# A change to a kernel

A Trainium2 kernel in Tile. Each change is traced through the code before it is run; then its result is given, and at the end why.

## The inputs

From the reference program:

~~~python
D_MODEL = 1024
BATCH = 1
SEQ = 256
DEPTH = 1
N_HEADS = 8
HEAD_DIM = 128
ATTN_WIDTH = N_HEADS * HEAD_DIM
ROPE_THETA = 10000.0
IDX_HEADS = 8
IDX_DIM = 64
IDX_TOPK_MAX = 256
Q_BLOCK = 32
SGU_GROUPS = 8
SGU_WIDTH = 1024
SGU_GROUP_DIM = SGU_WIDTH // SGU_GROUPS
CHUNK = 128
N_GROUPS = 4
EXPERTS_PER_GROUP = 8
N_EXPERTS = N_GROUPS * EXPERTS_PER_GROUP
TOP_K_INNER = 2
D_EXPERT = 256
NORM_EPS = 1e-6
SPLIT_SIZES = (ATTN_WIDTH, ATTN_WIDTH, ATTN_WIDTH,
               IDX_HEADS * IDX_DIM, IDX_DIM, IDX_HEADS,
               SGU_WIDTH, SGU_WIDTH,
               D_MODEL, D_MODEL)
D_IN_PROJ = sum(SPLIT_SIZES)
HEAD_DIM_2 = 64
A_HEADS = 4
B_HEADS = 4
C_HEADS = 8
C_KV_HEADS = 2
A_W = A_HEADS * HEAD_DIM_2
B_W = B_HEADS * HEAD_DIM_2
C_QW = C_HEADS * HEAD_DIM_2
C_KVW = C_KV_HEADS * HEAD_DIM_2
N_BRANCH = 3
IN_SIZES = (A_W, A_W, A_W, B_W, B_W, B_W, B_HEADS, C_QW, C_KVW, C_KVW, D_MODEL, D_MODEL, D_MODEL)
IN_COLS = sum(IN_SIZES)
MOBA_BLOCK = 256
def setup_inputs(seed=0):
    out = dict(first_inputs(seed))
    for name, value in second_inputs(seed + 1).items():
        if name != "x":
            out[name + "_2"] = value
    return out
def setup_inputs(seed=0):
    import zlib
    import numpy as np
    out = dict(_drawn_inputs(seed))
    spreads = {}
    factors = {'sgu_norm_g': 2.796,
     'b_router_group': 4.862,
     'b_router_expert': 3.831,
     'ln1_2': 2.712,
     'sinks_2': 5.041,
     'conv_b_2': 3.824,
     'ln2_2': 3.273}
    for name, (base, spread) in spreads.items():
        noise = np.random.default_rng([zlib.crc32(name.encode()), seed]).standard_normal(out[name].shape)
        drawn = base * np.exp(spread * noise) if base else spread * noise
        out[name] = __import__('jax').numpy.asarray(drawn.astype(out[name].dtype))
    for name, factor in factors.items():
        out[name] = (out[name] * factor).astype(out[name].dtype)
    return out
~~~

## The kernel

This version passes the check below. Parts that the changes do not touch are left out, as marked.

~~~python
import math
from contextlib import ExitStack, contextmanager
from collections import deque
import numpy as np
import concourse.bass as bass
import concourse.tile as tile
from concourse import mybir
from concourse.masks import make_identity
F32 = mybir.dt.float32
F32R = mybir.dt.float32r
BF16 = mybir.dt.bfloat16
I32 = mybir.dt.int32
U32 = mybir.dt.uint32
AF = mybir.ActivationFunctionType
OP = mybir.AluOpType
AX = mybir.AxisListType
P = 128
S = 256
NT = 2
D = 1024
KD = 8
# ... lines 22 to 26 left out
UNIT = 1024
class Ring:
    def __init__(self, nc):
        self.nc = nc
        self.units = []
        self.free = deque()
# ... lines 33 to 40 stand in the diff
            self.free.append((pool, tag, width, last))
        self.pump()
    def pump(self):
        while self.free and self.nload < len(self.units):
            slot = self.free.popleft()
            pool, tag, width, last = slot
# ... lines 47 to 58 left out
    def take(self):
        i = self.ntake
        self.ntake += 1
        return self.live[i][0], i
    def done(self, i):
        _, slot, left = self.live.pop(i)
        left[0] -= 1
        if left[0] == 0:
            self.free.append(slot)
            self.pump()
# ... lines 69 to 73 left out
def _build(ctx, tc, nc, a, out):
    consts = ctx.enter_context(tc.tile_pool(name="consts", bufs=1))
    psum = ctx.enter_context(tc.tile_pool(name="psum", bufs=1, space=bass.MemoryType.PSUM))
    dram = ctx.enter_context(tc.tile_pool(name="dram", bufs=1, space=bass.MemoryType.DRAM))
    big = ctx.enter_context(tc.tile_pool(name="big", bufs=1))
    def mm(shape, name="mm"):
        return psum.tile(shape, F32, name=name, tag="mm", bufs=4)
    def sm(shape, name="sm"):
        return psum.tile(shape, F32, name=name, tag="sm", bufs=4)
    def blk(n, shape, name, dt=F32):
        return big.tile(shape, dt, name=name, tag=f"B{n}", bufs=1)
    ring = Ring(nc)
    ring.add(a["u_in0"], 1024, 4)
    n_kiwi = 1
    ring.add(a["u_kw"], 576, 1)
    ring.add(a["u_in"], 1024, 56)
    ring.add(a["u_wa"], 1024, 8)
    ring.add(a["u_wb"], 1024, 8)
    ring.add(a["u_wout"], 1024, 8)
# ... lines 93 to 100 stand in the diff
    ring.add(a["u_mlp"], 1024, 66)
    turn = [0]
    def split(wt, n):
        w = turn[0] % 3
# ... lines 105 to 111 stand in the diff
        return wh, wl
    def dense_a(xh, xl, pss, k0, nk, kt, c0, n, stride):
        wt, i = ring.take()
        wh, wl = split(wt, nk * stride)
        ring.done(i)
        order = [(kk, t) for kk in range(nk) for t in range(NT)]
        if k0 + nk == kt:
            order = [(kk, t) for t in range(NT) for kk in range(nk)]
        for kk, t in order:
            k = k0 + kk
            rh = wh[:, kk * stride + c0:kk * stride + c0 + n]
            rl = wl[:, kk * stride + c0:kk * stride + c0 + n]
            lh = xh[:, k, t * P:(t + 1) * P]
            ll = xl[:, k, t * P:(t + 1) * P]
            nc.tensor.matmul(pss[t], lh, rh, start=(k == 0), stop=False)
            nc.tensor.matmul(pss[t], lh, rl, start=False, stop=False)
            nc.tensor.matmul(pss[t], ll, rh, start=False, stop=(k == kt - 1))
        return wh, wl
    def mat_b(ps, xh, xl, wh, wl, c, k, kt, first=True):
        nc.tensor.matmul(ps, wh[:, c:c + P], xh[:, k, :], start=(k == 0 and first), stop=False, skip_group_check=True)
        nc.tensor.matmul(ps, wh[:, c:c + P], xl[:, k, :], start=False, stop=False, skip_group_check=True)
        nc.tensor.matmul(ps, wl[:, c:c + P], xh[:, k, :], start=False, stop=(k == kt - 1), skip_group_check=True)
    def hilo(hi, lo, src):
        nc.scalar.activation(hi, src, AF.Copy)
        nc.vector.tensor_tensor(lo, src, hi.bitcast(F32), op=OP.subtract)
    def evac_scaled(dst, ps, sc, eng):
        if eng:
            nc.vector.tensor_scalar(dst, ps, sc, None, op0=OP.mult)
        else:
            nc.scalar.activation(dst, ps, AF.Copy, scale=sc)
    def rms_scale(dst, ss):
        n = ss.shape[-1]
        ms = consts.tile([P, n], F32, name="ms", tag=f"ms{n}", bufs=2)
        nc.vector.tensor_scalar(ms, ss, 1.0 / D, EPS, op0=OP.mult, op1=OP.add)
        nc.gpsimd.tensor_tensor(dst, ms, mhalf[:, :n], op=OP.pow)
    h = big.tile([P, NT, D], F32, name="h", tag="h", bufs=1)
    p3s = ExitStack()
    p3 = p3s.enter_context(tc.tile_pool(name="p3", bufs=1, side="right"))
    g1s = ExitStack()
    gap = g1s.enter_context(tc.tile_pool(name="gap1", bufs=1))
    def bcast(src, n):
        return bass.AP(tensor=src.tensor, offset=0, ap=[[0, P], [1, n]])
    warm = consts.tile([P, P], BF16, name="warm")
# ... lines 155 to 160 stand in the diff
    for i in range(4):
        nc.sync.dma_start(xn[:, 2 * i:2 * i + 2, :], a["xT"][:, 2 * i:2 * i + 2, :])
        if i < 3:
            ring.add_slots(big, [f"a{i}"])
    PPO = a["ppo"]
    RO = a["rowso"]
    rows = consts.tile([P, a["rows"].shape[1]], F32, name="rows")
# ... lines 168 to 170 left out
    def row(name):
        o, n = RO[name]
        return rows[:, o:o + n]
    posi = consts.tile([P, NT], I32, name="posi")
# ... lines 175 to 178 left out
    ident = consts.tile([P, P], F32, name="ident")
    make_identity(nc, ident)
    mhalf = consts.tile([P, 4], F32, name="mhalf")
    nc.vector.memset(mhalf, -0.5)
    halfpi = consts.tile([P, 1], F32, name="halfpi")
    nc.vector.memset(halfpi, math.pi / 2)
    def keep_warm(n):
# ... lines 186 to 203 stand in the diff
        t1 = p3.tile([P, 512], F32, name="rt1", tag="rt1", bufs=2)
        t2 = p3.tile([P, 512], F32, name="rt2", tag="rt2", bufs=2)
        w = n * d
        cv = cost[:, t, ::st]
        sv = sin2[:, t, :, ::st]
        nc.vector.tensor_tensor(t1[:, :w].rearrange("p (g d) -> p g d", d=half),
                                ps.rearrange("p (g d) -> p g d", d=half),
                                cv[:, None, :].to_broadcast([P, 2 * n, half]), op=OP.mult)
        p4 = ps.rearrange("p (h two d) -> p h two d", two=2, d=half)
        o4 = t2[:, :w].rearrange("p (h two d) -> p h two d", two=2, d=half)
        for j in range(2):
            nc.vector.tensor_tensor(o4[:, :, j, :], p4[:, :, 1 - j, :],
                                    sv[:, j, :][:, None, :].to_broadcast([P, n, half]), op=OP.mult)
        nc.vector.tensor_tensor(dst, t1[:, :w], t2[:, :w], op=OP.add)
        if dst2 is not None:
            nc.vector.tensor_tensor(dst2, t1[:, :w], t2[:, :w], op=OP.add)
    qiT = p3.tile([P, 4, S], F32, name="qiT")
    kiT = p3.tile([P, S], F32, name="kiT")
    wi = p3.tile([P, NT, 8], F32, name="wi")
    def proj_chunk():
        pss = [mm([P, 512]) for _ in range(NT)]
        for u in range(4):
            dense_a(xh, xl, pss, 2 * u, 2, KD, 0, 512, 512)
        return pss
    def transpose_into(dst, src, n, eng):
        pt = sm([P, 4, P])
        for j in range(n):
            nc.tensor.transpose(pt[:, j, :], src[:, j * P:(j + 1) * P], ident)
        if eng == "a":
# ... lines 233 to 239 stand in the diff
    rs1 = consts.tile([P, NT], F32, name="rs1")
    nc.vector.tensor_copy(ss[:, :NT], pss1)
    rms_scale(rs1, ss[:, :NT])
    inv = row("inv")
    posf = consts.tile([P, NT], F32, name="posf")
    nc.vector.tensor_copy(posf, posi)
    ang = p3.tile([P, NT, 64], F32, name="ang")
    nfl = p3.tile([P, NT, 64], F32, name="nfl")
    sint = p3.tile([P, NT, 64], F32, name="sint")
    cost = p3.tile([P, NT, 64], F32, name="cost")
    sin2 = p3.tile([P, NT, 2, 64], F32, name="sin2")
# ... lines 251 to 253 left out
    nc.vector.tensor_scalar(nfl, nfl, MAGIC, None, op0=OP.subtract)
# ... lines 255 to 259 left out
    nc.vector.tensor_scalar(ang, ang, 3.1415925, -3.1415925, op0=OP.min, op1=OP.max)
    nc.scalar.activation(sint, ang, AF.Sin)
    nc.scalar.activation(ang, ang, AF.Abs)
    nc.scalar.activation(cost, ang, AF.Sin, bias=halfpi, scale=-1.0)
    for t in range(NT):
        r = rs1[:, t:t + 1]
# ... lines 266 to 311 stand in the diff
        for h0 in range(0, 8, per):
            pscore = sm([P, per, nk])
            base = (h0 // (2 * per)) * 2 * per + (h0 // per) % 2
            hs = [base + 2 * j for j in range(per)]
            for j, hh in enumerate(hs):
                b0 = 64 * (hh % 2)
                nc.tensor.matmul(pscore[:, j, :], qiT[b0:b0 + 64, hh // 2, t * P:(t + 1) * P],
                                 kiT[b0:b0 + 64, :nk], start=True, stop=True)
            rel = p3.tile([P, 512], F32, name="rel", tag="rel", bufs=2)
            nc.scalar.activation(rel, pscore.rearrange("p a b -> p (a b)"), AF.Relu)
            for j, hh in enumerate(hs):
                rv = rel[:, j * nk:(j + 1) * nk]
                if hh == 0:
                    nc.vector.tensor_scalar(acc[:, :nk], rv, wi[:, t, 0:1], None, op0=OP.mult)
                else:
                    nc.vector.scalar_tensor_tensor(acc[:, :nk], rv, wi[:, t, hh:hh + 1], acc[:, :nk],
                                                   op0=OP.mult, op1=OP.add)
        wk = [p3.tile([P, S], F32, name=f"wk{i}", tag=f"wk{i}", bufs=1) for i in range(2)]
        nc.gpsimd.affine_select(out=wk[0][:, :nk], in_=acc[:, :nk], pattern=[[-1, nk]], compare_op=OP.is_ge,
                                fill=-BIG, base=t * P, channel_multiplier=1)
        for r in range(8):
            m8 = p3.tile([P, 8], F32, name="m8", tag="m8", bufs=2)
            nc.vector.max(out=m8, in_=wk[r % 2][:, :nk])
            nc.vector.match_replace(out=wk[(r + 1) % 2][:, :nk], in_to_replace=m8, in_values=wk[r % 2][:, :nk],
                                    imm_value=-2 * BIG)
        nc.vector.tensor_scalar(wk[1][:, :nk], wk[0][:, :nk], -1.5 * BIG, BIG, op0=OP.is_lt, op1=OP.mult)
# ... lines 338 to 347 stand in the diff
        lg = pool.tile([P, S], F32, name="lg", tag="lg", bufs=3)
        st = pool.tile([P, 4], F32, name="st", tag="st", bufs=6)
        nc.vector.tensor_tensor_reduce(lg[:, :nk], ps, bias_ap, -scale, init, OP.add, OP.min, st[:, 0:1])
        pr = pool.tile([P, S], F32, name="pr", tag="pr", bufs=3)
        nc.scalar.activation(pr[:, :nk], lg[:, :nk], AF.Exp, bias=st[:, 0:1], scale=-1.0, accum_out=st[:, 1:2])
        if sink is not None:
            nc.scalar.activation(st[:, 2:3], sink, AF.Exp, bias=st[:, 0:1])
            nc.vector.tensor_tensor(st[:, 1:2], st[:, 1:2], st[:, 2:3], op=OP.add)
        nc.vector.reciprocal(st[:, 3:4], st[:, 1:2])
# ... lines 357 to 392 stand in the diff
    ws = blk(0, [P, 2, D], "ws")
    wsT = ws[:, 0].rearrange("p (g s) -> p g s", g=8)
    sgug = ws[:, 1]
    nc.gpsimd.dma_start(wsT, a["wsT"])
    nc.gpsimd.dma_start(sgug, bcast(a["sgu_g"], D))
    nc.gpsimd.affine_select(out=wsT, in_=wsT, pattern=[[0, 8], [1, P]], compare_op=OP.is_ge, fill=0.0,
                            base=0, channel_multiplier=-1)
    ysh = blk(3, [P, 8, S], "ysh", F32R)
    ysl = blk(4, [P, 8, S], "ysl", F32R)
    bsg = ppv("sgu_b")
    def gating(t):
        bst = p2.tile([P, 2, 6], F32, name="bst", tag="bst", bufs=2)
        mv = p2.tile([P, 4], F32, name="mv", tag="mv", bufs=2)
        for c in range(2):
            nc.vector.bn_stats(out=bst[:, c, :], in_=sv[:, t, c * 512:(c + 1) * 512])
# ... lines 408 to 410 left out
        nc.vector.tensor_scalar(sv[:, t, :], sv[:, t, :], mv[:, 0:1], mv[:, 3:4], op0=OP.subtract, op1=OP.mult)
        nc.gpsimd.tensor_tensor(sv[:, t, :], sv[:, t, :], sgug, op=OP.mult)
        for c in range(2):
            pm = sm([P, 4, P])
            for g in range(4):
                gg = 4 * c + g
                nc.tensor.matmul(pm[:, g, :], wsT[:, gg, :], sv[:, t, gg * P:(gg + 1) * P], start=True, stop=True)
            for g in range(4):
                gg = 4 * c + g
                nc.vector.scalar_tensor_tensor(su[:, t, gg * P:(gg + 1) * P], pm[:, g, :], bsg[:, gg:gg + 1],
                                               su[:, t, gg * P:(gg + 1) * P], op0=OP.add, op1=OP.mult)
            pt = sm([P, 4, P])
            for g in range(4):
                gg = 4 * c + g
                nc.tensor.transpose(pt[:, g, :], su[:, t, gg * P:(gg + 1) * P], ident)
            hilo(ysh[:, 4 * c:4 * c + 4, t * P:(t + 1) * P], ysl[:, 4 * c:4 * c + 4, t * P:(t + 1) * P], pt)
    ga = gap.tile([P, NT, D], F32, name="ga")
    gb = gap.tile([P, NT, D], F32, name="gb")
    for i, dst in enumerate((ga, gb)):
        for c in range(2):
            pss = proj_chunk()
            for t in range(NT):
                nc.scalar.activation(dst[:, t, c * 512:(c + 1) * 512], pss[t], AF.Sigmoid, scale=rs1[:, t:t + 1])
# ... lines 434 to 436 left out
    for c in range(2):
        pss = [mm([P, 512]) for _ in range(NT)]
        for u in range(4):
            dense_a(ysh, ysl, pss, 2 * u, 2, KD, 0, 512, 512)
# ... lines 441 to 447 left out
    mTh = blk(1, [P, 8, S], "mTh", F32R)
    mTl = blk(2, [P, 8, S], "mTl", F32R)
    for c in range(2):
        pss = [mm([P, 512]) for _ in range(NT)]
        for u in range(4):
            dense_a(yTh, yTl, pss, 2 * u, 2, KD, 0, 512, 512)
        for t in range(NT):
# ... lines 455 to 457 left out
            pt = sm([P, 4, P])
# ... lines 459 to 480 left out
    def to_router(c):
        for k in range(4 * c, 4 * c + 4):
            pt = sm([P, NT, P])
# ... lines 484 to 496 left out
        pss = [mm([P, 512]) for _ in range(NT)]
# ... lines 498 to 601 left out
    m3 = m3s.enter_context(tc.tile_pool(name="m3", bufs=1, reuse_waits="tile"))
# ... lines 603 to 619 left out
    def beyond():
# ... lines 621 to 623 left out
        with tc.If(most > 32):
# ... lines 625 to 630 left out
            with tc.For_i(0, nw, 1):
                nc.vector.tensor_scalar(cgw, cgw, 32.0, None, op0=OP.subtract)
                for e in range(32):
# ... lines 634 to 646 left out
                    sl = m3.tile([32, 256], F32, name="sl", tag="sl", bufs=1)
                    gated_unit(sl, ph, rs)
                    pt = sm([P, 2, 32])
# ... lines 650 to 653 left out
                    for hf in range(2):
                        nc.sync.dma_start(w, a["u_exp"][24 * q + 16 + 4 * hf + j])
                        py = sm([32, 512])
# ... lines 657 to 664 left out
    def to_block2(c):
# ... lines 666 to 668 left out
        for k in range(4 * c, 4 * c + 4):
            if k % 2 == 0:
                pts = sm([P, 2, S])
            pt = pts[:, k % 2, :]
# ... lines 673 to 679 left out
    for q in range(8):
        if q == 7:
# ... lines 682 to 685 left out
            for k in range(0, KD, 4):
                for j in range(k, k + 4):
                    nc.vector.tensor_scalar(gfd[:, j, :], ident, ppv("gf")[:, j:j + 1], None, op0=OP.mult)
                pb = sm([P, 4, P])
# ... lines 690 to 713 left out
        sl = m3.tile([P, 256], F32, name="sl", tag="sl", bufs=1)
        gated_unit(sl, ph, rs)
        pt = sm([P, 2, P])
# ... lines 717 to 720 left out
        for hf in range(2):
            us = [ring.take() for _ in range(4)]
            py = sm([P, 512])
            for kk in range(2):
                for j in range(4):
                    nc.tensor.matmul(py[32 * j:32 * j + 32, :], at[:, kk, 32 * j:32 * j + 32],
                                     us[j][0][:, kk * 512:(kk + 1) * 512], start=(kk == 0), stop=(kk == 1),
                                     tile_position=(0, 32 * j))
            for _, i in us:
                ring.done(i)
            y = m3.tile([P, 512], F32, name="y", tag="y", bufs=1)
            if hf:
                nc.vector.tensor_scalar(y, py, gs, None, op0=OP.mult)
            else:
                nc.scalar.activation(y, py, AF.Copy, scale=gs)
            if q == 7 and hf == 1:
                uh = blk(1, [P, KD, S], "uh", F32R)
                ul = blk(2, [P, KD, S], "ul", F32R)
# ... lines 739 to 747 left out
    d1 = d1s.enter_context(tc.tile_pool(name="d1", bufs=1, side="right", reuse_waits="tile"))
# ... lines 749 to 751 left out
    cband = d1.tile([P, S], F32, name="cband")
    nc.vector.memset(cband, 0.0)
    nc.gpsimd.affine_select(out=cband, in_=cband, pattern=[[-1, S]], compare_op=OP.is_ge, fill=-BIG,
                            base=P, channel_multiplier=1)
    ssd = consts.tile([P, 2 * NT], F32, name="ssd")
    for t in range(NT):
        scr = blk(3 + t, [P, D], "scr")
        nc.scalar.activation(scr, h[:, t, :], AF.Square, accum_out=ssd[:, t:t + 1])
        nc.vector.tensor_tensor(x2[:, t, :], h[:, t, :], gfrow, op=OP.mult)
        scr = blk(3 + t, [P, D], "scr")
        nc.scalar.activation(scr, x2[:, t, :], AF.Square, accum_out=ssd[:, NT + t:NT + t + 1])
    ra = consts.tile([P, 3, NT], F32, name="ra")
# ... lines 764 to 768 left out
    rr = ra[:, 2, :]
    for t in range(NT):
        nc.vector.tensor_scalar(x2[:, t, :], x2[:, t, :], ra[:, 0, t:t + 1], None, op0=OP.mult)
    dg = d1.tile([P, S], F32, name="dg2")
    for t in range(NT):
        nc.vector.tensor_scalar(dg[:, t * P:(t + 1) * P], ident, rr[:, t:t + 1], None, op0=OP.mult)
    prb = sm([P, S])
    nc.tensor.matmul(prb, one2, dg, start=True, stop=True)
    rb = d1.tile([P, S], F32, name="rb")
    rbq = d1.tile([P, S], F32, name="rbq")
    nc.scalar.activation(rb, prb, AF.Copy)
# ... lines 780 to 793 stand in the diff
    qa, ka, qb, kb = (qk[:, i] for i in range(4))
    qcv = blk(5, [P, 2, 4, S], "qcv")
# ... lines 796 to 806 stand in the diff
        nc.gpsimd.dma_start(dst, bass.AP(tensor=drow.tensor, offset=drow.offset + h0 * 512,
                                         ap=[[1, P], [512, n], [1, S]]))
    pss = [mm([P, 512]) for _ in range(NT)]
    for u in range(4):
        dense_a(uh, ul, pss, 2 * u, 2, KD, 0, 512, 512)
    for t in range(NT):
        nc.scalar.activation(vab[:, t, :], pss[t], AF.Copy, scale=rr[:, t:t + 1])
    oh_ = blk(3, [P, 8, S], "oTh", F32R)
    ol_ = blk(4, [P, 8, S], "oTl", F32R)
# ... lines 816 to 827 stand in the diff
                pl = sm([P, nk])
                qt = t if extra else 1 - t
                nc.tensor.matmul(pl, qv[:, qt * P:(qt + 1) * P], kv[:, :nk], start=True, stop=extra is None)
                if extra is not None:
                    nc.tensor.matmul(pl, cx[64 * e:64 * e + 36, 4, t * P:(t + 1) * P],
                                     cx[64 * e:64 * e + 36, hh, :nk], start=False, stop=True)
                b = bias_of(hh)[:, (1 - t) * P:]
                if sink_of is None:
# ... lines 836 to 880 stand in the diff
    nc.scalar.activation(ee, az, AF.Exp)
    nc.vector.tensor_scalar(s_, ee, 2.0, None, op0=OP.add)
    nc.vector.reciprocal(s_, s_)
    nc.vector.tensor_tensor(s_, s_, ee, op=OP.mult)
    nc.vector.tensor_tensor(s2, s_, s_, op=OP.mult)
    nc.vector.tensor_scalar(po, s2, 1.0 / 17, 1.0 / 15, op0=OP.mult, op1=OP.add)
    for n in (13, 11, 9, 7, 5, 3, 1):
        nc.vector.tensor_tensor(po, po, s2, op=OP.mult)
        nc.vector.tensor_scalar(po, po, 1.0 / n, None, op0=OP.add)
    nc.vector.scalar_tensor_tensor(po, po, 2.0, s_, op0=OP.mult, op1=OP.mult)
    nc.vector.tensor_scalar(lm, fz, 0.0, None, op0=OP.min)
    lw = d1.tile([P, NT, 100], F32, name="lw")
    nc.vector.memset(lw, 0.0)
    for o in (0, 64):
        nc.vector.tensor_tensor(lw[:, :, o:o + 4], lm, po, op=OP.subtract)
        nc.vector.tensor_tensor(lw[:, :, o + 32:o + 36], po, lm, op=OP.subtract)
    tri = d1.tile([P, S], F32, name="tri")
    nc.vector.memset(tri, 1.0)
    nc.gpsimd.affine_select(out=tri[:, 0:P], in_=tri[:, 0:P], pattern=[[1, P]], compare_op=OP.is_ge, fill=0.0,
                            base=0, channel_multiplier=-1)
    pc = sm([100, S])
    nc.tensor.matmul(pc, lw[:, 0, :], tri, start=True, stop=False)
    nc.tensor.matmul(pc[:, P:], lw[:, 1, :], tri[:, 0:P], start=False, stop=True)
    sel = ppv("sel")[0:100]
# ... lines 905 to 919 stand in the diff
    for i in range(3):
        for c in range(2):
            pss = [mm([P, 512]) for _ in range(NT)]
            for u in range(4):
                dense_a(uh, ul, pss, 2 * u, 2, KD, 0, 512, 512)
            for t in range(NT):
                evac_scaled(gt[i][:, t, c * 512:(c + 1) * 512], pss[t], rr[:, t:t + 1], t)
# ... lines 927 to 930 left out
    ss3 = consts.tile([P, NT, 2], F32, name="ss3")
    mh2 = blk(1, [P, 8, S], "mh2", F32R)
    ml2 = blk(2, [P, 8, S], "ml2", F32R)
    for c in range(2):
        for i, (s0, nk) in enumerate(((0, 2), (2, 2), (4, 4))):
            pss = [mm([P, 512]) for _ in range(NT)]
            for u in range(nk // 2):
                dense_a(oh_[:, s0:s0 + nk, :], ol_[:, s0:s0 + nk, :], pss, 2 * u, 2, nk, 0, 512, 512)
# ... lines 939 to 944 left out
        for t in range(NT):
            pt = sm([P, 4, P])
            for j in range(4):
                nc.tensor.transpose(pt[:, j, :], gt[0][:, t, (4 * c + j) * P:(4 * c + j + 1) * P], ident)
            hilo(mh2[:, 4 * c:4 * c + 4, t * P:(t + 1) * P], ml2[:, 4 * c:4 * c + 4, t * P:(t + 1) * P], pt)
    e1s = ExitStack()
    e1 = e1s.enter_context(tc.tile_pool(name="e1", bufs=1, side="right"))
    lnf = e1.tile([P, D], F32, name="lnf")
    nc.gpsimd.dma_start(lnf, bcast(a["lnf"], D))
    one3 = e1.tile([P, P], F32, name="one3")
    nc.vector.memset(one3, 1.0)
    zh = blk(5, [P, KD, S], "zh", F32R)
    zl = blk(6, [P, KD, S], "zl", F32R)
    ln2 = ppv("ln2")
    for c in range(2):
        pss = [mm([P, 512]) for _ in range(NT)]
        for u in range(4):
            dense_a(mh2, ml2, pss, 2 * u, 2, KD, 0, 512, 512)
# ... lines 963 to 965 left out
        for k in range(4 * c, 4 * c + 4):
            if k % 2 == 0:
                pts = sm([P, 2, S])
            pt = pts[:, k % 2, :]
            for t in range(NT):
                nc.tensor.transpose(pt[:, t * P:(t + 1) * P], x2[:, t, k * P:(k + 1) * P], ident)
            nc.scalar.activation(zh[:, k, :], pt, AF.Copy, scale=ln2[:, k:k + 1])
            nc.vector.scalar_tensor_tensor(zl[:, k, :], pt, ln2[:, k:k + 1], zh[:, k, :].bitcast(F32),
                                           op0=OP.mult, op1=OP.subtract)
# ... lines 975 to 992 left out
    def up(j):
        pu = [sm([P, 2, S]) for _ in range(2)]
        for u in range(4):
            wt, i = ring.take()
            wh, wl = split(wt, 1024)
# ... lines 998 to 1020 left out
    def down(j, act):
        ah, al = act
        ws = []
        for hf in range(2):
            wt, i = ring.take()
# ... lines 1026 to 1029 left out
        for t, hf in order:
            wh, wl = ws[hf]
            for c0, c1 in ((0, 256), (256, 512)) if j == NJ - 1 and t * hf else ((0, 512),):
                ac = acc[t][hf][:, c0:c1]
                for kk in range(2):
                    lh = ah[:, kk, t * P:(t + 1) * P]
                    rh = wh[:, kk * 512 + c0:kk * 512 + c1]
# ... lines 1037 to 1092 left out
def layout(i):
# ... lines 1094 to 1100 left out
    q, k, v, qi, kw, su, sv, ga, gb = (w[:, s:e] for s, e in (
# ... lines 1102 to 1113 left out
    qc = w[:, 1540:2052].reshape(D, 2, 4, 64).transpose(0, 2, 1, 3).reshape(D, 512)
    vab = np.concatenate([w[:, 512:768], w[:, 1280:1536]], axis=1)
# ... lines 1116 to 1119 left out
    pa, pb, pc = (_units(f[n][0]).reshape(2, -1, P, 1024) for n in ("w_pa_2", "w_pb_2", "w_pc_2"))
# ... lines 1121 to 1132 left out
        for hh in range(4):
# ... lines 1134 to 1149 left out
    rparts = dict(inv=inv.astype(fl), iota=np.arange(32, dtype=fl), slot=slot.astype(fl),
                  br=np.concatenate([f["b_router_expert"][0], f["b_router_group"][0]]),
                  bf=f["b_f_2"][0], sinks=f["sinks_2"][0])
# ... lines 1153 to 1187 left out
~~~

## The check

Each version is built for the chip and then run in the instruction-level simulator with its race detector on. The run must end, and the outputs must be finite and agree with the reference within bounds. A version can fail by a data race, a semaphore race, a deadlock, NaN or inf, wrong values, a read of memory that it has not written, or a refusal by the build. The simulator fills memory that was never written with NaN and refuses most reads of bytes that still belong to an earlier tile. Tile gives a tile its slot at its first write; tiles of one tag take their slots in the order in which the code first writes them, while other ready work may be reordered; a deadlock over slots is found when the kernel is built.

## Change 1, to the kernel above

~~~diff
--- before.py
+++ after.py
@@ -33,8 +33,8 @@
         self.nload = 0
         self.ntake = 0
         self.live = {}
-    def add(self, dram, n, count):
-        for i in range(count):
+    def add(self, dram, n, count, first=0):
+        for i in range(first, first + count):
             self.units.append((dram[i], n))
     def add_slots(self, pool, tags, width=1, last=None):
         for tag in tags:
@@ -93,8 +93,9 @@
     moe0 = len(ring.units)
     ring.add(a["u_exp"], 1024, 192)
     moe1 = len(ring.units)
-    ring.add(a["u_c0"], 1024, 12)
+    ring.add(a["u_c0"], 1024, 8)
     ring.add(a["u_c3"], 520, 4)
+    ring.add(a["u_c0"], 1024, 4, 8)
     ring.add(a["u_c4"], 1024, 28)
     ring.add(a["u_p"], 1024, 8)
     ring.add(a["u_wo"], 1024, 8)
@@ -105,7 +106,7 @@
         turn[0] += 1
         wh = big.tile([P, UNIT], F32R, name="wh", tag=f"wh{w}", bufs=1)
         wl = big.tile([P, UNIT], F32R, name="wl", tag=f"wl{w}", bufs=1)
-        step = n if turn[0] > 1 else n // 2
+        step = n if turn[0] > 2 else n // 2
         for c in range(0, n, step):
             nc.scalar.activation(wh[:, c:c + step], wt[:, c:c + step], AF.Copy)
             nc.vector.tensor_tensor(wl[:, c:c + step], wt[:, c:c + step], wh[:, c:c + step].bitcast(F32), op=OP.subtract)
@@ -155,6 +156,8 @@
     nc.vector.memset(warm, 1.0)
     onec = consts.tile([P, 1], F32, name="onec")
     nc.vector.memset(onec, 1.0)
+    table = consts.tile([P, 1], F32, name="table")
+    nc.scalar.activation(table, onec, AF.Copy)
     pp = consts.tile([P, a["pp"].shape[1]], F32, name="pp")
     nc.scalar.dma_start(pp, a["pp"])
     xn = blk(0, [P, KD, S], "xn")
@@ -186,18 +189,16 @@
         junk = sm([P, P], name="junk")
         for _ in range(n):
             nc.tensor.matmul(junk, warm, warm, start=True, stop=True)
-    keep_warm(54)
+    keep_warm(50)
     xh = blk(1, [P, KD, S], "xh", F32R)
     xl = blk(2, [P, KD, S], "xl", F32R)
     g1 = ppv("g1")
     pss1 = sm([P, NT])
     sq = blk(5, [P, KD, S], "sq")
     for k in range(KD):
-        nc.scalar.activation(sq[:, k, :], xn[:, k, :], AF.Square)
-        if k:
-            nc.gpsimd.tensor_tensor(sq[:, 0, :], sq[:, 0, :], sq[:, k, :], op=OP.add)
-        nc.vector.tensor_scalar(xn[:, k, :], xn[:, k, :], g1[:, k:k + 1], None, op0=OP.mult)
-        hilo(xh[:, k, :], xl[:, k, :], xn[:, k, :])
+        nc.scalar.activation(xh[:, k, :], xn[:, k, :], AF.Copy, scale=g1[:, k:k + 1])
+        nc.vector.scalar_tensor_tensor(xl[:, k, :], xn[:, k, :], g1[:, k:k + 1], xh[:, k, :].bitcast(F32),
+                                       op0=OP.mult, op1=OP.subtract)
     def rope(dst, ps, n, d, t, dst2=None):
         half = d // 2
         st = 64 // half
@@ -233,7 +234,14 @@
             nc.scalar.activation(dst, pt[:, :n, :], AF.Copy)
         else:
             nc.vector.tensor_copy(dst, pt[:, :n, :])
-    pss = proj_chunk()
+    pss = [mm([P, 512]) for _ in range(NT)]
+    for u in range(4):
+        dense_a(xh, xl, pss, 2 * u, 2, KD, 0, 512, 512)
+        for k in (2 * u, 2 * u + 1):
+            nc.scalar.activation(sq[:, k, :], xn[:, k, :], AF.Square)
+            if k:
+                nc.gpsimd.tensor_tensor(sq[:, 0, :], sq[:, 0, :], sq[:, k, :], op=OP.add)
+            nc.vector.tensor_scalar(xn[:, k, :], xn[:, k, :], g1[:, k:k + 1], None, op0=OP.mult)
     for t in range(NT):
         nc.tensor.matmul(pss1[:, t:t + 1], sq[:, 0, t * P:(t + 1) * P], onec, start=True, stop=True)
     ss = consts.tile([P, 4], F32, name="ss")
@@ -266,46 +274,11 @@
         nc.vector.tensor_scalar(cost[:, t, :], cost[:, t, :], r, None, op0=OP.mult)
         nc.vector.tensor_scalar(sin2[:, t, 0, :], sint[:, t, :], r, -1.0, op0=OP.mult, op1=OP.mult)
         nc.vector.tensor_scalar(sin2[:, t, 1, :], sint[:, t, :], r, None, op0=OP.mult)
-    for t in range(NT):
-        qr = p3.tile([P, 512], F32, name="qr", tag="qr", bufs=2)
-        rope(qr, pss[t], 8, 64, t)
-        transpose_into(qiT[:, :, t * P:(t + 1) * P], qr, 4, "a")
-    wt, wi_i = ring.take()
-    pkw = sm([P, NT, 72])
-    for t in range(NT):
-        for k in range(KD):
-            nc.tensor.matmul(pkw[:, t, :], xn[:, k, t * P:(t + 1) * P], wt[:, k * 72:(k + 1) * 72],
-                             start=(k == 0), stop=(k == KD - 1))
-    ring.done(wi_i)
-    for t in range(NT):
-        kr = p3.tile([P, P], F32, name="kr", tag="kr", bufs=2)
-        rope(kr[:, :64], pkw[:, t, :64], 1, 64, t, dst2=kr[:, 64:])
-        nc.vector.tensor_scalar(wi[:, t, :], pkw[:, t, 64:72], rs1[:, t:t + 1], None, op0=OP.mult)
-        transpose_into(kiT[:, None, t * P:(t + 1) * P], kr, 1, "a")
-    t5s = blk(8, [32, 2, 512], "t5s")
-    ohc = t5s[:, 0, :]
-    mrow = t5s[0:12, 1, :]
-    nc.sync.dma_start(ohc, a["t5"])
-    tb = consts.tile([32, 12], F32, name="tb")
-    nc.sync.dma_start(tb, a["tbl"])
-    nc.sync.dma_start(mrow, a["t5m"])
-    pb = sm([12, 512])
-    nc.tensor.matmul(pb, tb, ohc, start=True, stop=True)
-    nc.vector.tensor_tensor(mrow, pb, mrow, op=OP.add)
-    drow = dram.tile([12, 512], F32, name="drow")
-    nc.gpsimd.dma_start(drow, mrow)
     qT = blk(3, [P, 8, S], "qT")
     kT = blk(4, [P, 8, S], "kT")
     v = blk(0, [P, NT, D], "v")
-    for dst in (qT, kT):
-        for c in range(2):
-            pss = proj_chunk()
-            for t in range(NT):
-                qr = p3.tile([P, 512], F32, name="qr", tag="qr", bufs=2)
-                rope(qr, pss[t], 4, 128, t)
-                transpose_into(dst[:, 4 * c:4 * c + 4, t * P:(t + 1) * P], qr, 4, "a")
     bias = [p3.tile([P, P * (t + 1)], F32, name=f"bias{t}") for t in range(NT)]
-    for t in range(NT):
+    def keep(t):
         nk = P * (t + 1)
         per = 512 // nk
         acc = p3.tile([P, S], F32, name="acc", tag="acc", bufs=1)
@@ -338,10 +311,60 @@
         nc.vector.tensor_scalar(wk[1][:, :nk], wk[1][:, :nk], BIG, None, op0=OP.subtract)
         nc.gpsimd.affine_select(out=bias[t], in_=wk[1][:, :nk], pattern=[[-1, nk]], compare_op=OP.is_ge,
                                 fill=-BIG, base=t * P, channel_multiplier=1)
-    for c in range(2):
-        pss = proj_chunk()
+    def index_rope():
+        for t in range(NT):
+            qr = p3.tile([P, 512], F32, name="qr", tag="qr", bufs=2)
+            rope(qr, psi[t], 8, 64, t)
+            transpose_into(qiT[:, :, t * P:(t + 1) * P], qr, 4, "a")
+        wt, wi_i = ring.take()
+        pkw = sm([P, NT, 72])
+        for t in range(NT):
+            for k in range(KD):
+                nc.tensor.matmul(pkw[:, t, :], xn[:, k, t * P:(t + 1) * P], wt[:, k * 72:(k + 1) * 72],
+                                 start=(k == 0), stop=(k == KD - 1))
+        ring.done(wi_i)
+        for t in range(NT):
+            kr = p3.tile([P, P], F32, name="kr", tag="kr", bufs=2)
+            rope(kr[:, :64], pkw[:, t, :64], 1, 64, t, dst2=kr[:, 64:])
+            nc.vector.tensor_scalar(wi[:, t, :], pkw[:, t, 64:72], rs1[:, t:t + 1], None, op0=OP.mult)
+            transpose_into(kiT[:, None, t * P:(t + 1) * P], kr, 1, "a")
+    def qk_rope(dst, c, pss):
+        for t in range(NT):
+            qr = p3.tile([P, 512], F32, name="qr", tag="qr", bufs=2)
+            rope(qr, pss[t], 4, 128, t)
+            transpose_into(dst[:, 4 * c:4 * c + 4, t * P:(t + 1) * P], qr, 4, "a")
+    def v_out(c, pss):
         for t in range(NT):
             nc.scalar.activation(v[:, t, c * 512:(c + 1) * 512], pss[t], AF.Copy, scale=rs1[:, t:t + 1])
+    psi = pss
+    late = index_rope
+    for name, c in (("q", 0), ("q", 1), ("k", 0), ("k", 1), ("v", 0), ("v", 1)):
+        pss = [mm([P, 512]) for _ in range(NT)]
+        for u in range(4):
+            dense_a(xh, xl, pss, 2 * u, 2, KD, 0, 512, 512)
+            if u == (0 if name + str(c) == "q0" else 0):
+                late()
+                if name + str(c) == "q1":
+                    keep(0)
+                elif name + str(c) == "v0":
+                    keep(1)
+        if name == "v":
+            late = lambda c=c, pss=pss: v_out(c, pss)
+        else:
+            late = lambda dst={"q": qT, "k": kT}[name], c=c, pss=pss: qk_rope(dst, c, pss)
+    late()
+    t5s = blk(8, [32, 2, 512], "t5s")
+    ohc = t5s[:, 0, :]
+    mrow = t5s[0:12, 1, :]
+    nc.sync.dma_start(ohc, a["t5"])
+    tb = consts.tile([32, 12], F32, name="tb")
+    nc.sync.dma_start(tb, a["tbl"])
+    nc.sync.dma_start(mrow, a["t5m"])
+    pb = sm([12, 512])
+    nc.tensor.matmul(pb, tb, ohc, start=True, stop=True)
+    nc.vector.tensor_tensor(mrow, pb, mrow, op=OP.add)
+    drow = dram.tile([12, 512], F32, name="drow")
+    nc.gpsimd.dma_start(drow, mrow)
     yTh = blk(5, [P, 8, S], "yTh", F32R)
     yTl = blk(6, [P, 8, S], "yTl", F32R)
     def softmax_t(pool, ps, bias_ap, nk, scale, init, sink=None):
@@ -357,36 +380,55 @@
         nc.vector.tensor_scalar(pr[:, :nk], pr[:, :nk], st[:, 3:4], None, op0=OP.mult)
         return pr
     FMAX = 3.0e38
-    for t in range(NT):
+    sv = blk(7, [P, NT, D], "sv")
+    todo = []
+    for c in range(2):
+        pss = [mm([P, 512]) for _ in range(NT)]
+        def unit(u, c=c, pss=pss):
+            dense_a(xh, xl, pss, 2 * u, 2, KD, 0, 512, 512)
+            if u == 3:
+                for t in range(NT):
+                    evac_scaled(sv[:, t, c * 512:(c + 1) * 512], pss[t], rs1[:, t:t + 1], t)
+        todo += [lambda u=u, f=unit: f(u) for u in range(4)]
+    groups = [(t, hp) for t in range(NT) for hp in range(0, 8, 2)]
+    def scores(t, hp):
         nk = P * (t + 1)
-        for h0 in range(0, 8, 4):
+        prs = []
+        for hh in (hp, hp + 1):
+            pl = sm([P, nk])
+            nc.tensor.matmul(pl, qT[:, hh, t * P:(t + 1) * P], kT[:, hh, :nk], start=True, stop=True)
+            prs.append(softmax_t(p3, pl, bias[t], nk, 128 ** -0.5, FMAX))
+        return prs
+    prs = scores(*groups[0])
+    for i, (t, hp) in enumerate(groups):
+        todo.pop(0)()
+        n = 2 * (t + 1)
+        pt = sm([P, 4, P])
+        for e in range(2):
+            for j in range(t + 1):
+                nc.tensor.transpose(pt[:, e * (t + 1) + j, :], prs[e][:, j * P:(j + 1) * P], ident)
+        pT = p3.tile([P, 4, P], F32, name="pT", tag="pT", bufs=2)
+        nc.scalar.activation(pT[:, :n, :], pt[:, :n, :], AF.Copy)
+        if i + 1 < len(groups):
+            prs = scores(*groups[i + 1])
+        h0 = hp // 4 * 4
+        if hp == h0:
             py = sm([P, 4, P], name="py")
-            for hp in range(h0, h0 + 4, 2):
-                pT = p3.tile([P, 4, P], F32, name="pT", tag="pT", bufs=2)
-                pt = sm([P, 4, P])
-                for hh in (hp, hp + 1):
-                    pl = sm([P, nk])
-                    nc.tensor.matmul(pl, qT[:, hh, t * P:(t + 1) * P], kT[:, hh, :nk], start=True, stop=True)
-                    pr = softmax_t(p3, pl, bias[t], nk, 128 ** -0.5, FMAX)
-                    for j in range(t + 1):
-                        nc.tensor.transpose(pt[:, (hh - hp) * (t + 1) + j, :], pr[:, j * P:(j + 1) * P], ident)
-                n = 2 * (t + 1)
-                nc.scalar.activation(pT[:, :n, :], pt[:, :n, :], AF.Copy)
-                for hh in (hp, hp + 1):
-                    for j in range(t + 1):
-                        nc.tensor.matmul(py[:, hh - h0, :], v[:, j, hh * P:(hh + 1) * P],
-                                         pT[:, (hh - hp) * (t + 1) + j, :], start=(j == 0), stop=(j == t))
+        for e in range(2):
+            hh = hp + e
+            for j in range(t + 1):
+                nc.tensor.matmul(py[:, hh - h0, :], v[:, j, hh * P:(hh + 1) * P], pT[:, e * (t + 1) + j, :],
+                                 start=(j == 0), stop=(j == t))
+        if hp != h0:
             hilo(yTh[:, h0:h0 + 4, t * P:(t + 1) * P], yTl[:, h0:h0 + 4, t * P:(t + 1) * P], py)
     p3s.close()
     p2s = ExitStack()
     p2 = p2s.enter_context(tc.tile_pool(name="p2", bufs=1, side="right"))
-    sv = blk(7, [P, NT, D], "sv")
     su = blk(8, [P, NT, D], "su")
-    for dst in (sv, su):
-        for c in range(2):
-            pss = proj_chunk()
-            for t in range(NT):
-                evac_scaled(dst[:, t, c * 512:(c + 1) * 512], pss[t], rs1[:, t:t + 1], t)
+    for c in range(2):
+        pss = proj_chunk()
+        for t in range(NT):
+            evac_scaled(su[:, t, c * 512:(c + 1) * 512], pss[t], rs1[:, t:t + 1], t)
     for dst in (sv, su):
         for t in range(NT):
             nc.scalar.activation(dst[:, t, :], dst[:, t, :], AF.Gelu_apprx_tanh)
@@ -780,14 +822,14 @@
     nc.scalar.activation(rbq, prb, AF.Copy, scale=0.125)
     def chunk_b(nblk, n, kt=KD, kper=2):
         pss = [mm([P, 2, S]) for _ in range((nblk + 1) // 2)]
-        for u in range(kt // kper):
+        def unit(u):
             wt, i = ring.take()
             wh, wl = split(wt, kper * n)
             ring.done(i)
             for kk in range(kper):
                 for b in range(nblk):
                     mat_b(pss[b // 2][:, b % 2, :], uh, ul, wh, wl, kk * n + b * P, u * kper + kk, kt, b % 2 == 0)
-        return pss
+        return pss, [lambda u=u: unit(u) for u in range(kt // kper)]
     def evac_b(dst, ps, r, back=False):
         nc.vector.tensor_tensor(dst[:, :, ::-1] if back else dst, ps, r[:, None, :].to_broadcast([P, 2, S]), op=OP.mult)
     qk = blk(0, [P, 4, 2, S], "qk")
@@ -796,11 +838,11 @@
     qc = qcv[:, 0]
     vab = qcv[:, 1].rearrange("p (t a) s -> p t (a s)", t=NT)
     kc = d1.tile([P, S], F32, name="kc")
-    def qk_chunk(dq, dk, back=False):
-        pss = chunk_b(4, 512)
-        evac_b(dq, pss[0], rbq, back)
-        evac_b(dk, pss[1], rb)
-    qk_chunk(qa, ka, True)
+    pss, todo = chunk_b(4, 512)
+    for f in todo:
+        f()
+    evac_b(qa, pss[0], rbq, True)
+    evac_b(ka, pss[1], rb)
     tb4 = d1.tile([P, 4, S], F32, name="tb4")
     tb8 = blk(8, [P, 8, S], "tb8")
     for dst, h0, n in ((tb4, 0, 4), (tb8, 4, 8)):
@@ -816,12 +858,12 @@
     sinks = row("sinks")
     nsink = consts.tile([P, 8], F32, name="nsink")
     nc.vector.tensor_scalar(nsink, sinks, -1.0, None, op0=OP.mult)
-    def heads2(t, slot0, nslots, qk, bias_of, v_of, extra=None, sink_of=None):
-        nk = P * (t + 1)
-        po_ = sm([P, nslots, P], name="po")
-        for sl in range(nslots):
-            pt = sm([P, 4, P])
-            pT = d1.tile([P, 4, P], F32, name="pT2", tag="pT2", bufs=2)
+    def attention(slot0, nslots, qk, bias_of, v_of, extra=None, sink_of=None, todo=()):
+        todo = list(todo)
+        groups = [(t, sl) for t in range(NT) for sl in range(nslots)]
+        def scores(t, sl):
+            nk = P * (t + 1)
+            prs = []
             for e in range(2):
                 hh = 2 * sl + e
                 qv, kv = qk(hh)
@@ -836,45 +878,50 @@
                     pr = softmax_t(d1, pl, b, nk, 1.0, FMAX)
                 else:
                     pr = softmax_t(d1, pl, b, nk, 1.0, nsink[:, hh:hh + 1], sink=sinks[:, hh:hh + 1])
+                prs.append(pr)
+            return prs
+        prs = scores(*groups[0])
+        for i, (t, sl) in enumerate(groups):
+            if todo:
+                todo.pop(0)()
+            n = 2 * (t + 1)
+            pt = sm([P, 4, P])
+            for e in range(2):
                 for j in range(t + 1):
-                    nc.tensor.transpose(pt[:, e * (t + 1) + j, :], pr[:, j * P:(j + 1) * P], ident)
-            n = 2 * (t + 1)
+                    nc.tensor.transpose(pt[:, e * (t + 1) + j, :], prs[e][:, j * P:(j + 1) * P], ident)
+            pT = d1.tile([P, 4, P], F32, name="pT2", tag="pT2", bufs=2)
             nc.scalar.activation(pT[:, :n, :], pt[:, :n, :], AF.Copy)
+            if i + 1 < len(groups):
+                prs = scores(*groups[i + 1])
+            if sl == 0:
+                po_ = sm([P, nslots, P], name="po")
             for e in range(2):
                 hh = 2 * sl + e
                 for j in range(t + 1):
                     nc.tensor.matmul(po_[64 * e:64 * e + 64, sl, :], v_of(hh, j), pT[:, e * (t + 1) + j, :],
                                      start=(j == 0), stop=(j == t))
-        hilo(oh_[:, slot0:slot0 + nslots, t * P:(t + 1) * P], ol_[:, slot0:slot0 + nslots, t * P:(t + 1) * P],
-             po_ if extra else po_[:, :, ::-1])
+            if sl == nslots - 1:
+                hilo(oh_[:, slot0:slot0 + nslots, t * P:(t + 1) * P], ol_[:, slot0:slot0 + nslots, t * P:(t + 1) * P],
+                     po_ if extra else po_[:, :, ::-1])
+        for f in todo:
+            f()
     def half(x, hh):
         return x[64 * (hh % 2):64 * (hh % 2) + 64, hh // 2, :]
-    for t in range(NT):
-        heads2(t, 0, 2, lambda hh: (half(qa, hh), half(ka, hh)), lambda hh: tb4[:, hh, :],
-               lambda hh, j: vab[:, j, 64 * hh:64 * hh + 64])
-    qk_chunk(qb, kb)
-    pk = mm([P, S])
-    pvf = [mm([P, 132]) for _ in range(NT)]
-    for u in range(4):
-        wt, i = ring.take()
-        wh, wl = split(wt, 520)
-        ring.done(i)
-        for kk in range(2):
-            k = 2 * u + kk
-            mat_b(pk, uh, ul, wh, wl, kk * 260, k, KD)
-            rh = wh[:, kk * 260 + 128:kk * 260 + 260]
-            rl = wl[:, kk * 260 + 128:kk * 260 + 260]
-            for t in range(NT):
-                lh = uh[:, k, t * P:(t + 1) * P]
-                nc.tensor.matmul(pvf[t], lh, rh, start=(k == 0), stop=False)
-                nc.tensor.matmul(pvf[t], lh, rl, start=False, stop=False)
-                nc.tensor.matmul(pvf[t], ul[:, k, t * P:(t + 1) * P], rh, start=False, stop=(k == KD - 1))
-    nc.vector.tensor_tensor(kc, pk, rb, op=OP.mult)
+    pkv = [mm([P, 260]) for _ in range(NT)]
+    attention(0, 2, lambda hh: (half(qa, hh), half(ka, hh)), lambda hh: tb4[:, hh, :],
+              lambda hh, j: vab[:, j, 64 * hh:64 * hh + 64],
+              todo=[lambda u=u: dense_a(uh, ul, pkv, 2 * u, 2, KD, 0, 260, 260) for u in range(4)])
+    kct = d1.tile([P, NT, P], F32, name="kct")
+    pt = sm([P, NT, P])
+    for t in range(NT):
+        nc.vector.tensor_scalar(kct[:, t, :], pkv[t][:, 0:128], rr[:, t:t + 1], None, op0=OP.mult)
+        nc.tensor.transpose(pt[:, t, :], kct[:, t, :], ident)
+    nc.scalar.activation(kc, pt.rearrange("p a b -> p (a b)"), AF.Copy)
     vc = d1.tile([P, NT, P], F32, name="vc")
     fz = d1.tile([P, NT, 4], F32, name="fz")
     for t in range(NT):
-        nc.scalar.activation(vc[:, t, :], pvf[t][:, 0:128], AF.Copy, scale=rr[:, t:t + 1])
-        nc.vector.scalar_tensor_tensor(fz[:, t, :], pvf[t][:, 128:132], rr[:, t:t + 1], row("bf"), op0=OP.mult, op1=OP.add)
+        nc.scalar.activation(vc[:, t, :], pkv[t][:, 128:256], AF.Copy, scale=rr[:, t:t + 1])
+        nc.vector.scalar_tensor_tensor(fz[:, t, :], pkv[t][:, 256:260], rr[:, t:t + 1], row("bf"), op0=OP.mult, op1=OP.add)
     lf = d1.tile([P, 6, NT, 4], F32, name="lf")
     az, ee, s_, s2, po, lm = (lf[:, i] for i in range(6))
     nc.vector.scalar_tensor_tensor(az, fz, -1.0, fz, op0=OP.mult, op1=OP.min)
@@ -905,15 +952,18 @@
     cx = d1.tile([100, 5, S], F32, name="cx")
     for i in range(5):
         nc.vector.tensor_scalar(cx[:, i, :], pc, sel[:, 2 * i:2 * i + 1], sel[:, 2 * i + 1:2 * i + 2], op0=OP.mult, op1=OP.add)
-    for t in range(NT):
-        heads2(t, 2, 2, lambda hh: (half(qb, hh), half(kb, hh)), lambda hh: cband,
-               lambda hh, j: vab[:, j, 256 + 64 * hh:256 + 64 * hh + 64], extra=True)
-    pss = chunk_b(4, 512)
+    pss, todo = chunk_b(4, 512)
+    for f in todo:
+        f()
+    evac_b(qb, pss[0], rbq)
+    evac_b(kb, pss[1], rb)
+    pss, todo = chunk_b(4, 512)
+    attention(2, 2, lambda hh: (half(qb, hh), half(kb, hh)), lambda hh: cband,
+              lambda hh, j: vab[:, j, 256 + 64 * hh:256 + 64 * hh + 64], extra=True, todo=todo)
     evac_b(qc[:, 0:2, :], pss[0], rbq, True)
     evac_b(qc[:, 2:4, :], pss[1], rbq, True)
-    for t in range(NT):
-        heads2(t, 4, 4, lambda hh: (qc[64 * (hh // 4):64 * (hh // 4) + 64, hh % 4, :], kc[64 * (hh // 4):64 * (hh // 4) + 64, :]),
-               lambda hh: tb8[:, hh, :], lambda hh, j: vc[:, j, 64 * (hh // 4):64 * (hh // 4) + 64], sink_of=True)
+    attention(4, 4, lambda hh: (qc[64 * (hh // 4):64 * (hh // 4) + 64, hh % 4, :], kc[64 * (hh // 4):64 * (hh // 4) + 64, :]),
+              lambda hh: tb8[:, hh, :], lambda hh, j: vc[:, j, 64 * (hh // 4):64 * (hh // 4) + 64], sink_of=True)
     d2s = ExitStack()
     d2 = d2s.enter_context(tc.tile_pool(name="d2", bufs=1))
     gt = [d2.tile([P, NT, D], F32, name=f"gt{i}") for i in range(2)] + [blk(7, [P, NT, D], "gt2")]
~~~

### Trace

1. The hunks, in the diff's order.
- `Ring.add` gains `first`; it indexes `dram[i]`.
- The unit list for `u_c0`/`u_c3` becomes 8 + 4 + 4 (`u_c0` 0..7, `u_c3` 0..3, `u_c0` 8..11).
- `split` halves its step for the first two units instead of the first one; tags `wh{w}`, `wl{w}`.
- A new `table` constant [P,1] and a ScalarE copy are added.
- `keep_warm` goes from 54 to 50. The xh/xl preparation now scales from `xn`; squares and the in-place `xn` scaling move behind the first projection's `dense_a` calls.
- The index rope, kiwi projection, keep masks, q/k/v ropes and evacuations become functions run one unit late; the t5 work moves behind them.
- First attention: software pipelined, with `sv` projection units interleaved; PSUM tags `sm` and `mm`.
- Block 2: `chunk_b` returns closures, `heads2` becomes `attention`, and the k/v/f projection becomes a 260-wide `dense_a` plus two transposes.

2. `add`: default `first=0` gives `range(0, count)`, as before. `ring.add(a["u_c0"], 1024, 4, 8)` gives 8, 9, 10, 11, inside the former 12. This closes.

3. Block-2 unit order. The takes are: qa/ka through `chunk_b(4, 512)`, four units, `u_c0` 0..3; vab `dense_a`, four units, 4..7; then `attention(0, ...)` with four todos, each `dense_a(..., 0, 260, 260)`, `u_c3` 0..3; then qb/kb, `u_c0` 8..11; then qc, the first of `u_c4`. There are 4·2 = 8 groups over t and sl for the 4-slot case and 4 for the 2-slot case, so `todo.pop(0)()` issues all four before `pkv` is read, and any rest is flushed by `for f in todo`. The order of takes agrees with the order of adds, and width 520 = 2·260 agrees with `split(wt, nk * stride)`.

4. `split` step: `turn[0]` is raised before the test, so units 1 and 2 use halves of 512 and later units use the whole `n`. Both cover the columns 0..n-1. No problem.

5. xh/xl preparation: `xh = Copy(xn·g1)` is written as F32R, and `xl = xn·g1 − xh` reads `xn` before the later in-place `tensor_scalar(xn, xn, g1)`. Tile orders the write after both reads. `sq[:, k, :]` is squared before that scaling in code order, so it sees the raw values, as before. `pss1` reads `sq[:, 0]` after k = 7 has been added. `table` reads `onec`, which is written just above. This closes.

6. Ring order in block 1. Does each take still get the unit meant for it? The list is built by unchanged lines:
`ring.add(a["u_in0"], 1024, 4)`, `ring.add(a["u_kw"], 576, 1)`, `ring.add(a["u_in"], 1024, 56)`.
So units 0..3 are `u_in0`, unit 4 is `u_kw`, and unit 5 is `u_in[0]`. `take` is strictly sequential: `i = self.ntake`, `self.ntake += 1`, `return self.live[i][0], i`.

Before the change, `proj_chunk` took 0..3, then `wt, wi_i = ring.take()` took 4, then the q projection began at 5. That agrees with the list.

7. The same count after the change. The loop over `for u in range(4): dense_a(xh, xl, pss, ...)` takes 0..3. Then `late = index_rope`, and the loop starts with name "q", c 0:
- u = 0: `dense_a(xh, xl, pss, 0, 2, KD, 0, 512, 512)` runs `wt, i = ring.take()` first, so it takes unit 4, which is `u_kw`.
- Only then comes `if u == (0 if name + str(c) == "q0" else 0): late()`. Both branches give 0, so `index_rope` runs after that `dense_a`. Its `ring.take()` takes unit 5, `u_in[0]`.
- u = 1..3 take units 6, 7, 8, which are `u_in[1..3]`.

Can a line swap the two? The hunk at old line 93 alters only the `u_c0`/`u_c3` adds, and the context before it, which holds `u_kw`, is not in the diff. `Ring.take` is not in the diff either. No line closes this.

8. What the wrong take reads. In `dense_a`, `split(wt, nk * stride)` is `split(wt, 1024)`. `turn[0]` is 5, so `step = 1024`, and `nc.scalar.activation(wh[:, 0:1024], wt[:, 0:1024], AF.Copy)` reads 1024 columns. The unit was registered as `(dram[i], 576)`, so its load carries 576 columns; columns 576..1023 have no data from it. The pump's load lines (47 to 58) are left out, so the tile's own shape is not seen. If the tile is a full `UNIT` slot, 448 columns were never written as part of this tile: they hold NaN, or bytes of the unit that used the slot earlier, and the read is refused. If the tile is only 576 wide, the slice goes past its end, and either the read is out of bounds or the builder objects to the shape.

9. What follows, should the read be let through: q chunk 0 would multiply by kiwi weights for k = 0 and 1, and `pkw` would take its 72-column slices from `u_in[0]`. Finite results would then be wrong in the index scores and in q. Both are later than the read in step 8.

10. PSUM slots in the new loops. `psi` holds two `mm` slots while q0's pair takes the other two; `late()` at u = 0 evacuates `psi` before q1's pair is first written. Each later pair does likewise. In the first attention the sequence of `sm` first writes is pt, pl, pl, py, pt, pl, pl, then the `hilo` that frees py; four slots with py held leave three for pt and two pl, and each of those is evacuated before its slot is wanted again. No cycle is seen.

11. The remaining places. `v = blk(0)` shares the slot with `xn`; its first write is `v_out` in the v1 pass, after `index_rope`'s matmuls have read `xn`. `kct` and its transposes: `pkv[t][:, 0:128]` is scaled by `rr` per partition, transposed into `pt`, and copied to `kc`; this equals the old `pk·rb`. The vector reads take one PSUM input each, so the PSUM page's limit of one PSUM tensor input holds. `mm([P, 260])` is 1040 bytes, inside one 2 KiB bank.

12. Weighing. The fault of steps 7 and 8 is certain on every schedule, because it is fixed by the order of Python calls. It is met at q0's first unit, well before any other new access. The expected form is a read of columns that the 576-wide load did not write, or that still belong to the slot's former tile. A shape refusal by the build is the main alternative, since the tile's width is on left-out lines; wrong values come behind that. Forecast: the version fails with a read of unwritten or foreign bytes.

Verdict before the run: it reads memory that it has not written, or goes out of bounds (chance of passing: 3 in 100).

### Result

The version read memory that it had not written, or went out of bounds.

~~~text
RuntimeError: Attempt to read data for sbuf tensor a4_99 (id: 18) accessed memory that's partially uninitialized
~~~

## Trying a fix

Steps 7 and 8 found this: tensor `a4_99` is likely ring slot `a4` holding the 576-column kiwi unit, unit 4, read 1024 wide. The list must put one `u_in` unit before `u_kw`; mending there keeps the rope one unit late.

~~~diff
--- before.py
+++ after.py
@@ -86,6 +86,7 @@
     ring.add(a["u_in0"], 1024, 4)
     n_kiwi = 1
+    ring.add(a["u_in"], 1024, n_kiwi)
     ring.add(a["u_kw"], 576, 1)
-    ring.add(a["u_in"], 1024, 56)
+    ring.add(a["u_in"], 1024, 56 - n_kiwi, n_kiwi)
     ring.add(a["u_wa"], 1024, 8)
     ring.add(a["u_wb"], 1024, 8)
~~~

Units 0 to 3 stay `u_in0`, unit 4 becomes `u_in[0]`, unit 5 `u_kw`, and units 6 to 60 `u_in[1..55]`, so both takes match their widths. The total remains 61, leaving `moe0` unchanged. The left-out load lines could treat the unit after unit 4 specially, and a later race or PSUM fault could have been hidden; the printed take counts and slot orders show neither, so passing is likely. Chance of passing: 87 in 100.

The patched version passed the check.

The run confirms that the list now agrees with the takes, and it showed no second fault; the patched version was not run on a chip. The patch cures the fault by reordering the adds: it adds no wait and gives up no part of the change. Taking the kiwi unit before q0's first `dense_a` would also mend it, untested. The cause's reading of `a4` as a ring slot rests on left-out lines, as its "likely" says.

## Why change 1 failed

The deciding rule comes from the code: `take` hands units out strictly in list order, whatever the caller expects, so the order and widths of the adds must equal those of the takes. Before the change the kiwi take was the first take after the one `proj_chunk()` of the index projection, and nothing else protected it. A chip would be harmed too: q0 would use kiwi columns and stale bytes as weights, and `pkw` would use `u_in[0]`.

The trace in hindsight. Steps 6 and 7 decided it, and they hold.

Step 10 is incomplete in "the sequence of `sm` first writes is pt, pl, pl, py": `prs = scores(*groups[0])` runs before the loop, so two pl come first; from there on its order is right until the last group, which has no next scores.

Step 12 is false in "well before any other new access": the `table` copy, the new xh/xl preparation, and the first loop's squares and in-place scaling of `xn` come before q0's first unit in the code.

Step 8 left the tile's width open, since the load lines are left out; the failing version was built and the read was stopped as partly uninitialized, so no shape refusal by the build came first. Its other form, bytes of the slot's former unit, is not what the message reports. Step 10's claim that no slot cycle arises is borne out by the build of both versions, and the patched version ran to the end.

To carry over. When a change moves a `take` from a sequential weight ring past another consumer, list the takes in execution order against the adds, unit by unit and with widths, including the blocks whose `add` lines the diff leaves alone.
